# A change to a kernel

A Trainium2 kernel in Tile. Each change is traced through the code before it is run; then its result is given, and at the end why.

## The inputs

From the reference program:

~~~python
D_MODEL = 1024
BATCH = 1
SEQ = 1024
DEPTH = 1
GRID_W = 64
CTX_LEN = 256
S5_WIDTH = 512
S5_GROUP_CH = 16
S5_GROUPS = S5_WIDTH // S5_GROUP_CH
S5_STATE = 64
DT_MIN = 1e-3
DT_MAX = 1e-1
CONV_WIDTH = 512
CONV_K = 3
N_EXPERT_GROUPS = 4
EXPERTS_PER_GROUP = 8
N_EXPERTS = N_EXPERT_GROUPS * EXPERTS_PER_GROUP
EXPERT_FF = 512
TOP_K_IN_GROUP = 2
EXPERT_BLOCK = 128
IN_PROJ_WIDTH = S5_WIDTH + 3 * CONV_WIDTH + 2 * D_MODEL
ALPHA = (2.0 * DEPTH) ** 0.25
BETA = (8.0 * DEPTH) ** -0.25
LN_EPS = 1e-6
POS_BASE = 10000.0
kernel_name = 'hybrid_s5_shortconv_hmoe_prefix_block'
~~~

The reference program's inputs, by name, type and shape:

~~~text
x: float32 [1, 1024, 1024]
c: float32 [1, 1024]
ctx: float32 [1, 256, 1024]
c_ctx: float32 [1024]
w_ada: float32 [1, 1024, 6144]
b_ada: float32 [1, 6144]
w_in: float32 [1, 1024, 4096]
s5_log_dt_f: float32 [1, 32]
s5_a_re_f: float32 [1, 32, 64]
s5_a_im_f: float32 [1, 32, 64]
s5_b_re_f: float32 [1, 32, 64, 16]
s5_b_im_f: float32 [1, 32, 64, 16]
s5_c_re_f: float32 [1, 32, 16, 64]
s5_c_im_f: float32 [1, 32, 16, 64]
s5_log_dt_b: float32 [1, 32]
s5_a_re_b: float32 [1, 32, 64]
s5_a_im_b: float32 [1, 32, 64]
s5_b_re_b: float32 [1, 32, 64, 16]
s5_b_im_b: float32 [1, 32, 64, 16]
s5_c_re_b: float32 [1, 32, 16, 64]
s5_c_im_b: float32 [1, 32, 16, 64]
s5_d: float32 [1, 32, 16]
s5_w_glu_val: float32 [1, 512, 1024]
s5_w_glu_gate: float32 [1, 512, 1024]
conv_w: float32 [1, 3, 512]
conv_w_out: float32 [1, 512, 1024]
w_o: float32 [1, 1024, 1024]
ln1_g: float32 [1, 1024]
ln1_b: float32 [1, 1024]
router_w_group: float32 [1, 1024, 4]
router_b_group: float32 [1, 4]
router_w_expert: float32 [1, 1024, 32]
router_b_expert: float32 [1, 32]
exp_w_gate: float32 [1, 32, 1024, 512]
exp_w_up: float32 [1, 32, 1024, 512]
exp_w_down: float32 [1, 32, 512, 1024]
ln2_g: float32 [1, 1024]
ln2_b: float32 [1, 1024]
~~~

## The kernel

This version passes the check below. Parts that the changes do not touch are left out, as marked.

~~~python
import math
from contextlib import ExitStack
import concourse.bass as bass
import concourse.tile as tile
from concourse import mybir
from concourse.masks import make_identity
from concourse._compat import with_exitstack
F32 = mybir.dt.float32
F32R = mybir.dt.float32r
BF16 = mybir.dt.bfloat16
I32 = mybir.dt.int32
AF = mybir.ActivationFunctionType
ALU = mybir.AluOpType
AX = mybir.AxisListType
PSUM = bass.MemoryType.PSUM
DRAM = bass.MemoryType.DRAM
P = 128
T = 1024
D = 1024
NT = T // P
NK = D // P
NE = 32
FF = 512
NPAIR = 16
CH = 8
NJ = T // CH
NJC = 32
ALPHA = 2.0 ** 0.25
EPS = 1e-6
SLOTS = 128
NB = 8
SHIFT = 64.0
MAGIC = 12582912.0
# ... lines 34 to 41 left out
def block_kernel(ctx: ExitStack, tc: tile.TileContext, I, out):
    nc = tc.nc
    V, S, G, PE = nc.vector, nc.scalar, nc.gpsimd, nc.tensor
    def pool(stack, name, bufs=1, **kw):
        return stack.enter_context(tc.tile_pool(name=name, bufs=bufs, reuse_waits="tile", **kw))
    const = pool(ctx, "const")
    scratch = pool(ctx, "scratch", space=DRAM)
    ld = nc.sync.dma_start
    def dram(name, shape, dtype=F32):
        return scratch.tile(shape, dtype, tag=name, name=name)
    def sb(pl, name, shape, dtype=F32, **kw):
        return pl.tile(shape, dtype, tag=kw.pop("tag", name), name=name, **kw)
# ... lines 54 to 56 left out
    y_d = dram("y_d", [2 * T, D])
# ... lines 58 to 74 left out
    S.activation(sc, sc, AF.Silu)
    def split(hi, lo, src, eng=None):
        S.activation(hi, src, AF.Copy)
        (eng or V).tensor_tensor(lo, src, hi.bitcast(F32), op=ALU.subtract)
    def mm3(ps, a, b, first, last):
        PE.matmul(ps, a[0], b[0], start=first, stop=False)
        PE.matmul(ps, a[0], b[1], start=False, stop=False)
        PE.matmul(ps, a[1], b[0], start=False, stop=last)
    def ln_stats(pl, src):
        st = sb(pl, "st", [P, 2, 6])
        V.bn_stats(st[:, 0, :], src[:, 0:512])
        V.bn_stats(st[:, 1, :], src[:, 512:1024])
        mv = sb(pl, "mv", [P, 2])
        V.bn_aggr(mv, st)
        ve = sb(pl, "ve", [P, 1])
        V.tensor_scalar(ve, mv[:, 1:2], EPS, None, op0=ALU.add)
        rs = sb(pl, "rs", [P, 1])
        G.tensor_tensor(rs, ve, neghalf, op=ALU.pow)
        return mv[:, 0:1], rs
# ... lines 94 to 109 left out
    st1 = ExitStack()
    rawp = pool(st1, "raw", 2)
    lp = pool(st1, "ln", 2)
    wup = pool(st1, "wu")
    ps1 = pool(st1, "ps1", space=PSUM)
    def prep_small(sp):
        sh = [P, 2, NPAIR]
        def t(name):
            return sb(sp, name, sh, bufs=1)
        sa = sb(sp, "sa", [P, 6, NPAIR], bufs=1)
        S.dma_start(sa, I["s5_a"])
        sbm = sb(sp, "sbm", [P, 4, NPAIR, 16], bufs=1)
        S.dma_start(sbm, I["s5_b"])
        are, aim = sa[:, 0:2, :], sa[:, 2:4, :]
        dt, th, kk, mag, sn, cs, t1, t2 = (t(n) for n in ("dt", "th", "kk", "mag", "sn", "cs", "t1", "t2"))
        ki = sb(sp, "ki", sh, I32, bufs=1)
        def exp_to(o, x):
            V.tensor_scalar(x, x, 88.0, -87.0, op0=ALU.min, op1=ALU.max)
            V.tensor_scalar(kk, x, LOG2E, MAGIC, op0=ALU.mult, op1=ALU.add)
            V.tensor_scalar(kk, kk, MAGIC, None, op0=ALU.subtract)
            V.scalar_tensor_tensor(t1, kk, -LN2_HI, x, op0=ALU.mult, op1=ALU.add)
            V.scalar_tensor_tensor(t1, kk, -LN2_LO, t1, op0=ALU.mult, op1=ALU.add)
            V.tensor_scalar(ki, kk, 127.0, None, op0=ALU.add)
            V.tensor_scalar(ki, ki, 23, None, op0=ALU.logical_shift_left)
            V.tensor_scalar(o, t1, 1.0 / 5040, None, op0=ALU.mult)
            for n in (720, 120, 24, 6, 2, 1):
                V.scalar_tensor_tensor(o, o, 1.0 / n, t1, op0=ALU.add, op1=ALU.mult)
            V.scalar_tensor_tensor(o, o, 1.0, ki.bitcast(F32), op0=ALU.add, op1=ALU.mult)
# ... lines 138 to 141 left out
        V.tensor_scalar(kk, th, INV2PI, MAGIC, op0=ALU.mult, op1=ALU.add)
        V.tensor_scalar(kk, kk, MAGIC, None, op0=ALU.subtract)
        for c in (C1, C2, C3):
            V.scalar_tensor_tensor(th, kk, -c, th, op0=ALU.mult, op1=ALU.add)
        V.tensor_scalar(th, th, 0.5, None, op0=ALU.mult)
# ... lines 147 to 149 left out
        for n in range(5, 0, -1):
            sg = -1.0 if n % 2 else 1.0
            V.scalar_tensor_tensor(sn, sn, sg / math.factorial(2 * n + 1), t2, op0=ALU.add, op1=ALU.mult)
            V.scalar_tensor_tensor(cs, cs, sg / math.factorial(2 * n), t2, op0=ALU.add, op1=ALU.mult)
        V.scalar_tensor_tensor(t1, sn, 1.0, th, op0=ALU.add, op1=ALU.mult)
        V.tensor_scalar(cs, cs, 1.0, None, op0=ALU.add)
        V.scalar_tensor_tensor(sn, t1, 2.0, cs, op0=ALU.mult, op1=ALU.mult)
# ... lines 157 to 192 left out
        def bro(ap):
            return ap.unsqueeze(3).to_broadcast([P, 2, NPAIR, 16])
        bre, bim = sbm[:, 0:2], sbm[:, 2:4]
        V.tensor_tensor(bb[:, 0], bro(fr), bre, op=ALU.mult)
        V.tensor_tensor(b1, bro(fi), bim, op=ALU.mult)
        V.tensor_sub(bb[:, 0], bb[:, 0], b1)
        V.tensor_tensor(bb[:, 1], bro(fr), bim, op=ALU.mult)
        V.tensor_tensor(b1, bro(fi), bre, op=ALU.mult)
# ... lines 201 to 207 left out
    def ada_piece(n):
        w = sb(rawp, "raw", [P, NK, 256])
        ld(w, I["w_ada"][n])
        return w
    mt_ps = sb(ps1, "mt", [P, 16, 2])
    def mod_out(q):
        V.scalar_tensor_tensor(modT[:, q, :], mt_ps[:, q, :], 0.0 if q < 8 else 1.0,
                               bT[:, q:q + 1].to_broadcast([P, 2]), op0=ALU.add, op1=ALU.add)
    for x, n in enumerate((0, 4, 1, 5, 2, 6, 3, 7)):
        w = ada_piece(n)
        if x % 3 != 2:
# ... lines 219 to 221 left out
            mrow = sb(lp, "mrow", [2, 256])
            S.activation(mrow, pm, AF.Copy)
            for q in (2 * n, 2 * n + 1):
                PE.transpose(mt_ps[:, q, :], mrow[:, (q - 2 * n) * P:(q - 2 * n + 1) * P], ident[0:2, 0:2])
        else:
            acc = sb(lp, "acc", [P, 2, 256])
            for v in range(2):
# ... lines 229 to 231 left out
            for q in (2 * n, 2 * n + 1):
                for v in range(2):
                    PE.matmul(mt_ps[:, q, v:v + 1], acc[:, v, (q - 2 * n) * P:(q - 2 * n + 1) * P], ones, start=True, stop=True)
        for q in (2 * n, 2 * n + 1):
            mod_out(q)
# ... lines 237 to 240 left out
    def ln_tile(src, off, pos):
        xt = sb(lp, "xt", [P, D])
        ld(xt, src)
        if pos is not None:
            pp = sb(ps1, "tp", [P, 512], bufs=3)
            PE.matmul(pp, sel[:, pos, :], cemb, start=True, stop=True)
            G.tensor_tensor(xt[:, 0:512], xt[:, 0:512], posr, op=ALU.add)
            V.tensor_add(xt[:, 512:1024], xt[:, 512:1024], pp)
# ... lines 249 to 251 left out
        V.tensor_scalar(xn, xt, mu, rs, op0=ALU.subtract, op1=ALU.mult)
        which = 0 if pos is not None else 1
        for q in range(2):
            pt = sb(ps1, "tp", [P, 4, P], bufs=3)
# ... lines 256 to 259 left out
            for z in range(4):
                k = 4 * q + z
                S.activation(tm[:, z, :], pt[:, z, :], AF.Identity,
                             scale=modT[:, 8 + k, which:which + 1], bias=modT[:, k, which:which + 1])
            a, b = hh[:, 4 * q:4 * q + 4, off:off + P], hl[:, 4 * q:4 * q + 4, off:off + P]
            V.tensor_copy(a, tm)
            (G if q else V).tensor_tensor(b, tm, a.bitcast(F32), op=ALU.subtract)
    CO = T - 2 * P
    for j in range(2):
# ... lines 269 to 271 left out
    for i in range(2):
        w = sb(rawp, "raw", [P, 4, 512])
        ld(w, I["w_u"][i])
        for z in range(2):
            split(wuh[:, 4 * i + 2 * z:4 * i + 2 * z + 2], wul[:, 4 * i + 2 * z:4 * i + 2 * z + 2], w[:, 2 * z:2 * z + 2], G)
    for m in range(4):
        pu = sb(ps1, "pu", [P, 512], bufs=2)
        for k in range(NK):
            mm3(pu[:, 0:256], (wuh[:, k, m * P:(m + 1) * P], wul[:, k, m * P:(m + 1) * P]),
                (hh[:, k, CO:T], hl[:, k, CO:T]), k == 0, k == NK - 1)
        ut = sb(lp, "ut", [P, 256], bufs=1)
        S.activation(ut, pu[:, 0:256], AF.Copy)
        ucj = sb(wup, "ucj", [NJC, 8, CH, 16])
        for q in range(2):
# ... lines 286 to 292 left out
        for z in range(8):
            PE.transpose(pt[:, z * NJC:(z + 1) * NJC], ucj[:, z].rearrange("p s c -> p (s c)"), ident[0:NJC, 0:NJC])
        split(uch[:, 8 * m:8 * m + 8], ucl[:, 8 * m:8 * m + 8], pt[:, 0:256].rearrange("p (a b) -> p a b", a=8))
    for i in range(NT):
        ln_tile(I["x"][i], i * P, i)
        pu = sb(ps1, "pu", [P, 512], bufs=2)
        for k in range(NK):
            mm3(pu, (hh[:, k, i * P:(i + 1) * P], hl[:, k, i * P:(i + 1) * P]), (wuh[:, k, :], wul[:, k, :]), k == 0, k == NK - 1)
        S.activation(uj[:, :, i, :], pu.rearrange("p (g c) -> p g c", c=16), AF.Copy)
    st1.close()
    gp = ExitStack()
# ... lines 304 to 307 left out
    def gemm_unit(u):
        w = sb(rawq, "raw", [P, NK, P])
        ld(w, I["w_r"][u])
        wh, wl = sb(wq, "wh", [P, NK, P], F32R), sb(wq, "wl", [P, NK, P], F32R)
        split(wh, wl, w, G)
        pg = [sb(ps2, f"g{n}", [P, 512], bufs=2) for n in range(2)]
        for n in range(2):
            for k in range(NK):
                mm3(pg[n], (wh[:, k, :], wl[:, k, :]), (hh[:, k, n * 512:(n + 1) * 512], hl[:, k, n * 512:(n + 1) * 512]),
                    k == 0, k == NK - 1)
        return pg
    def merge_unit(u):
        pg = gemm_unit(12 + u)
        for n in range(2):
            sg = sb(sgp, "sg", [P, 512])
            S.activation(sg, pg[n], AF.Sigmoid)
            S.dma_start(sig_d[u, :, n * 512:(n + 1) * 512], sg)
    pp = ExitStack()
    sp = pool(pp, "prep")
# ... lines 327 to 334 left out
    QN = 4
    full = [P, QN, CH, 16]
    def cmul(eng, n, q, tab, d, lo, a, b, c_, d_, op_re, op_im):
        sl = slice(QN * q, QN * q + QN)
        def pw(r):
            return tab[:, d, r, sl, lo:lo + CH].unsqueeze(3).to_broadcast(full)
        def mt(ap):
            return ap[:, sl].unsqueeze(2).to_broadcast(full)
        re, im, x, y = (sb(sp, f"c{n}{z}", full) for z in "rixy")
        eng.tensor_tensor(re, pw(0), mt(a), op=ALU.mult)
# ... lines 345 to 348 left out
        eng.tensor_tensor(im, im, y, op=op_im)
        return re, im
    def store(dst, hi, lo):
        for n, s_ in enumerate((hi, lo)):
            ld(dst(n), s_.bitcast(F32))
    def prep_v(q, d):
        tab, lo = (pd, 1) if d == 0 else (pa, 0)
        br, bi = bb[:, 0, d], bb[:, 1, d]
        vv = cmul(V, 0, q, tab, d, lo, br, bi, bi, br, ALU.subtract, ALU.add)
        for r in range(2):
            pt = sb(ps2, "t", [P, 4, P], bufs=4)
            for z in range(4):
                PE.transpose(pt[:, z, :], vv[r][:, z].rearrange("p a b -> p (a b)"), ident)
            svh, svl = sb(sp, "svh", [P, 8, 64], F32R, bufs=2), sb(sp, "svl", [P, 8, 64], F32R, bufs=2)
            split(svh, svl, pt.rearrange("p z (g n) -> p (z g) n", g=2))
            dr = (2 * d + r) * 64
            store(lambda n: w_d[n, 8 * q:8 * q + 8, :, dr:dr + 64].rearrange("g s n -> s g n"), svh, svl)
    def prep_r(q):
        kk = sb(sp, "kk", [32, QN, 17, 16])
        sl = slice(QN * q, QN * q + QN)
        bps = []
        for d in range(2):
# ... lines 371 to 376 left out
        for z in range(QN):
            for n, (d, r) in enumerate(((0, 0), (0, 1), (1, 0), (1, 1))):
                PE.matmul(k0[:, z, :], bps[d][:, r, z, :], (scm[:, d] if r == 0 else ncim[:, d])[:, QN * q + z, :],
                          start=(n == 0), stop=(n == 3))
        dd = sb(sp, "dd", [32, QN, 16])
# ... lines 382 to 384 left out
        for d in range(2):
            tab, lo = (pa, 1) if d == 0 else (pd, 0)
            cr, ci, ni = scm[:, d], scm[:, 2 + d], ncim[:, d]
            rr = cmul(G if d else V, d, q, tab, d, lo, cr, ci, ni, cr, ALU.subtract, ALU.subtract)
            pk = sb(ps2, "t", [P, 4, P], bufs=4)
            for z in range(4):
                for r in range(2):
                    PE.matmul(pk[0:32, z, :], bps[d][:, r, z, :],
                              rr[r][:, z].rearrange("p a b -> p (a b)"), start=(r == 0), stop=(r == 1))
            dst = kk[:, :, 9:17, :] if d == 0 else kk[:, :, 0:8, :]
            S.activation(dst, pk[0:32].rearrange("p a (t c) -> p a t c", t=CH), AF.Copy)
            for r in range(2):
                rh, rl = (sb(sp, f"r{x}", [P, QN, P], F32R, bufs=2) for x in "hl")
                split(rh, rl, rr[r].rearrange("p q a b -> p q (a b)"), G if r else V)
                store(lambda n: r_d[n, sl, :, 2 * d + r, :].rearrange("q p t -> p q t"), rh, rl)
        kh, kl = (sb(sp, f"k{x}", [32, QN, 272], F32R) for x in "hl")
        split(kh, kl, kk.rearrange("p q t c -> p q (t c)"))
        store(lambda n: k_d[n, sl].rearrange("q p x -> p q x"), kh, kl)
    def prep_m():
        for s in range(CH):
            for n in range(2):
                ld(w_d[n, :, s * 16:(s + 1) * 16, 256:384],
                   k_d[n].rearrange("q (h c) x -> (q h) c x", h=2)[:, :, (8 - s) * 16:(16 - s) * 16])
# ... lines 408 to 417 left out
    def s5_in(pr):
# ... lines 419 to 426 left out
        uh, ul = sb(s5w, "uh", [P, 2, P], F32R), sb(s5w, "ul", [P, 2, P], F32R)
        split(uh, ul, pt[:, 0:256].rearrange("p (a b) -> p a b", a=2))
        vj = sb(s5w, "vj", [P, 4, 2, 64])
        vjc = sb(s5w, "vjc", [NJC, 4, 2, 64])
        for h in range(2):
            g = 2 * pr + h
            pv = sb(ps2, "t", [P, 512], bufs=4)
            mm3(pv[:, 0:384], (uh[:, h, :], ul[:, h, :]), (wh[:, h, :], wl[:, h, :]), True, True)
            S.activation(vj[:, :, h, :], pv[:, 0:256].rearrange("p (a b) -> p a b", a=4), AF.Copy)
            V.tensor_copy(uj[:, g].rearrange("p s c -> p (s c)"), pv[:, 256:384])
            pc = sb(ps2, "t", [P, 512], bufs=4)
            mm3(pc[0:NJC, 0:256], (uch[:, g, :], ucl[:, g, :]), (wh[:, h, 0:256], wl[:, h, 0:256]), True, True)
            V.tensor_copy(vjc[:, :, h, :], pc[0:NJC, 0:256].rearrange("p (a b) -> p a b", a=4))
        pv = sb(ps2, "t", [P, 4, P], bufs=4)
# ... lines 441 to 444 left out
        for d in range(2):
            for src, dst, n in ((pv, vs, NJ), (pc, vc, NJC)):
                s_ = src[:, 2 * d:2 * d + 2, :]
                o_ = dst[:, 1:n + 1, :].rearrange("p j (d r q) -> p d r q j", d=2, r=2)[:, d, :, pr, :]
                if n == NJ:
                    S.activation(o_, s_ if d == 0 else s_[:, :, ::-1], AF.Copy)
                else:
                    V.tensor_copy(o_, s_ if d == 0 else s_[:, :, ::-1])
    def scan_step(buf, i):
        cur = buf[:, i, :].rearrange("p (d r q) -> p d r q", d=2, r=2)
        new = buf[:, i + 1, :].rearrange("p (d r q) -> p d r q", d=2, r=2)
        a = sb(s5w, "sa1", [P, 2, 2, NPAIR], bufs=2)
        b = sb(s5w, "sa2", [P, 2, 2, NPAIR], bufs=2)
        V.tensor_tensor(a, cur, ca, op=ALU.mult)
        V.tensor_tensor(b, cur[:, :, ::-1, :], cb, op=ALU.mult)
        V.tensor_tensor(new, new, a, op=ALU.add)
        V.tensor_tensor(new, new, b, op=ALU.add)
    def conv_unit(m):
        z = sb(cvp, "z", [P, T])
        pg = gemm_unit(m)
        for n in range(2):
            S.activation(z[:, n * 512:(n + 1) * 512], pg[n], AF.Copy)
        pg = gemm_unit(8 + m)
        v = sb(cvp, "v", [P, T])
# ... lines 469 to 471 left out
        w0, w1, w2 = (cw[:, q, m:m + 1] for q in range(3))
        S.activation(ac, v, AF.Copy, scale=w1)
        L = T - P
        V.scalar_tensor_tensor(ac[:, P:T], v[:, 0:L], w0, ac[:, P:T], op0=ALU.mult, op1=ALU.add)
        V.scalar_tensor_tensor(ac[:, 0:L], v[:, P:T], w2, ac[:, 0:L], op0=ALU.mult, op1=ALU.add)
        def edge(t_, t0):
            return t_[:, t0 * P:(t0 + 1) * P].rearrange("p (r j) -> p r j", j=8)
        a0, a7, v0, v7 = edge(ac, 0), edge(ac, 7), edge(v, 0), edge(v, 7)
        V.scalar_tensor_tensor(a0[:, :, 1:8], v7[:, :, 0:7], w0, a0[:, :, 1:8], op0=ALU.mult, op1=ALU.add)
        V.scalar_tensor_tensor(a7[:, :, 0:7], v0[:, :, 1:8], w2, a7[:, :, 0:7], op0=ALU.mult, op1=ALU.add)
        pg = gemm_unit(4 + m)
        for n in range(2):
            vb = sb(sgp, "sg", [P, 512])
            V.tensor_mul(vb, pg[n], ac[:, n * 512:(n + 1) * 512])
            S.dma_start(vb_d[m, :, n * 512:(n + 1) * 512], vb)
# ... lines 487 to 514 left out
    def readout(pr):
        r = rpad[pr % 2]
        for h in range(2):
            s_ = slice(64 * h, 64 * h + 64)
            for n in range(2):
                ld(r[s_, n, :, h * P:(h + 1) * P].bitcast(F32), r_d[n, pr, s_])
        sh_, sl_ = sb(rp, "ssh", [P, 4, P], F32R), sb(rp, "ssl", [P, 4, P], F32R)
        for d in range(2):
            src = vs[:, 0:NJ, :].rearrange("p j (d r q) -> p d r q j", d=2, r=2)[:, d, :, pr, :]
            if d == 1:
                src = src[:, :, ::-1]
            split(sh_[:, 2 * d:2 * d + 2], sl_[:, 2 * d:2 * d + 2], src, G)
        py = sb(ps2, "t", [P, 512], bufs=4)[:, 0:256]
        for dr in range(4):
            mm3(py, (sh_[:, dr, :], sl_[:, dr, :]), (r[:, 0, dr, :], r[:, 1, dr, :]), dr == 0, dr == 3)
        yv = uj[:, 2 * pr:2 * pr + 2].rearrange("p g s c -> p (g s c)")
        V.tensor_add(yv, yv, py)
    for m in range(4):
        conv_unit(m)
# ... lines 534 to 545 left out
    for m in range(4):
        for q in range(2):
            pt = sb(ps3, "tp", [P, 4, P], bufs=2)
            for z in range(4):
                PE.transpose(pt[:, z, :], ys[:, m, 4 * q + z, :], ident)
            split(yh[:, m, q * 512:(q + 1) * 512], yl[:, m, q * 512:(q + 1) * 512], pt.rearrange("p a b -> p (a b)"))
    ph3.close()
    mid.close()
    late = pool(ctx, "late")
    g2 = sb(late, "g2b", [P, D])
    lg = sb(late, "lg", [P, NT, 36])
    tbs = sb(late, "tbs", [P, NE, NB, 4], I32)
    nbi = sb(late, "nbi", [P, NE], I32)
    nbm = sb(late, "nbm", [P, 1], I32)
    mg = ExitStack()
# ... lines 561 to 566 left out
    ps4 = pool(ph4, "ps4", space=PSUM)
    fill = sb(gt, "fill", [P, NE * NB, 4], I32, bufs=1)
    G.memset(fill, -1)
    G.memset(fill[:, :, 2:4], 0)
    ld(tab_d, fill.rearrange("p a b -> p (a b)"))
    def ada_rest(q):
        w = sb(gt, "aw", [P, NK, 256], bufs=1)
        ld(w, I["w_ada"][8 + q])
        acc = sb(gt, "acc", [P, 256])
        V.tensor_scalar(acc, w[:, 0, :], sc[:, 0, 0:1], None, op0=ALU.mult)
        for k in range(1, NK):
            V.scalar_tensor_tensor(acc, w[:, k, :], sc[:, k, 0:1], acc, op0=ALU.mult, op1=ALU.add)
        pb = sb(ps4, "ab", [1, 256])
        PE.matmul(pb, ones, acc, start=True, stop=True)
        br, mr = sb(gt, "br", [1, 256]), sb(gt, "mr", [1, 256])
        ld(br, I["b_ada"][0:1, 2048 + q * 256:2048 + (q + 1) * 256])
        V.tensor_add(mr, pb, br)
        ld(mod_d[q // 4:q // 4 + 1, (q % 4) * 256:(q % 4 + 1) * 256], mr)
    vh, vl = sb(vp, "vh", [P, 4, T], F32R), sb(vp, "vl", [P, 4, T], F32R)
    for m in range(4):
        vb = sb(gt, "vb", [P, T])
        ld(vb, vb_d[m])
        split(vh[:, m], vl[:, m], vb, G)
    for m in range(NK):
        ws = []
        for x, nm in enumerate(("w_val", "w_gate", "w_cout")):
            w = sb(gw, "gr", [P, 4, P], bufs=3)
            ld(w, I[nm][m])
            a, b = sb(gw, f"wh{x}", [P, 4, P], F32R), sb(gw, f"wl{x}", [P, 4, P], F32R)
            split(a, b, w, G)
            ws.append((a, b))
        for n in range(2):
            c = slice(n * 512, (n + 1) * 512)
            sga, sgb = sb(gt, "sga", [P, 512]), sb(gt, "sgb", [P, 512])
            ld(sga, sig_d[m, :, c])
            ld(sgb, sig_d[8 + m, :, c])
            po, pv, pg = (sb(ps4, t_, [P, 512], bufs=2) for t_ in ("po", "pv", "pg"))
            for ps_, (a, b), (rh, rl) in ((po, ws[2], (vh, vl)), (pg, ws[1], (yh, yl)), (pv, ws[0], (yh, yl))):
                for k in range(4):
                    mm3(ps_, (a[:, k, :], b[:, k, :]), (rh[:, k, c], rl[:, k, c]), k == 0, k == 3)
            sgm = sb(gt, "sgm", [P, 512])
            S.activation(sgm, pg, AF.Sigmoid)
            G.tensor_tensor(sgm, sgm, sga, op=ALU.mult)
            V.tensor_mul(sgb, po, sgb)
            V.tensor_mul(sga, pv, sgm)
            V.tensor_add(sga, sga, sgb)
            split(mh[:, m, c], ml[:, m, c], sga)
        ada_rest(2 * m)
        ada_rest(2 * m + 1)
    ph4.close()
    yo.close()
    POOL_LO = (5,)
    ph5 = ExitStack()
    op = pool(ph5, "wo", side="right")
    o2 = pool(ph5, "o2", 2, side="right")
    q1 = pool(ph5, "rq", side="right")
    ps5 = pool(ph5, "ps5", space=PSUM)
    woh, wol = sb(op, "woh", [P, NK, D], F32R), sb(op, "wol", [P, NK, D], F32R)
    for i in range(NK):
        w = sb(o2, "ow", [P, D])
        ld(w, I["w_o"][i])
        split(woh[:, i], wol[:, i], w, G if i % 2 else V)
    bc = {}
    for n, nm in enumerate(("g1", "sh2", "sc2")):
        bc[nm] = sb(op, nm, [P, D])
        ld(bc[nm], mod_d[n].partition_broadcast(P))
    V.tensor_scalar(bc["sc2"], bc["sc2"], 1.0, None, op0=ALU.add)
    ld(g2, mod_d[3].partition_broadcast(P))
    l1g, l1b = sb(op, "l1g", [P, D]), sb(op, "l1b", [P, D])
    ld(l1g, I["ln1_g"].partition_broadcast(P))
    ld(l1b, I["ln1_b"].partition_broadcast(P))
    rw = sb(op, "rw", [P, NK, 36])
    ld(rw, I["w_rt"])
    rb = sb(op, "rb", [P, 36])
    ld(rb, I["b_rt"].partition_broadcast(P))
    ii = sb(q1, "ii", [P, P], I32)
    G.iota(ii, [[1, P]], base=0, channel_multiplier=0)
    iota = sb(q1, "iota", [P, P])
    V.tensor_copy(iota, ii)
    i64 = sb(q1, "i64", [P, 8])
    V.tensor_scalar(i64, iota[:, 0:8], -SHIFT, None, op0=ALU.add)
    ent = sb(q1, "ent", [P, NT, 2, 4], I32)
    G.memset(ent, 0)
    G.iota(ent[:, :, :, 0], [[P, NT], [0, 2]], base=0, channel_multiplier=1)
    G.iota(ent[:, :, :, 1], [[P, NT], [T, 2]], base=0, channel_multiplier=1)
    pid = sb(q1, "pid", [P, 1], I32)
    G.iota(pid, [[0, 1]], base=0, channel_multiplier=1)
    pidf = sb(q1, "pidf", [P, 1])
    V.tensor_copy(pidf, pid)
    lt = sb(q1, "lt", [P, P], BF16)
    V.tensor_scalar(lt, iota, pidf, None, op0=ALU.is_gt)
    onb = sb(q1, "onb", [P, P], BF16)
    V.memset(onb, 1.0)
    mb = sb(q1, "mb", [P, NT, NE], BF16)
    slot = sb(q1, "slot", [P, NT, 2], I32)
    tab_rows = tab_d.rearrange("s (r f) -> (s r) f", f=4)
    def route(i0, n):
        def t(name, *w):
            full_ = sb(q1, name, [P, 4] + list(w))
            return full_[:, 0:n]
        def bro(ap, w):
            return ap.to_broadcast([P, n, w])
        def first_max(vals, w, mx, oh, tmp, idx):
            io = i64[:, 0:w].unsqueeze(1).to_broadcast([P, n, w])
            V.tensor_reduce(mx, vals, axis=AX.X, op=ALU.max)
            V.tensor_tensor(tmp, vals, bro(mx, w), op=ALU.is_equal)
            V.scalar_tensor_tensor(tmp, tmp, -SHIFT, io, op0=ALU.mult, op1=ALU.add)
            V.tensor_reduce(idx, tmp, axis=AX.X, op=ALU.min)
            V.tensor_scalar(idx, idx, SHIFT, None, op0=ALU.add)
            V.tensor_tensor(oh, io, bro(idx, w), op=ALU.is_equal)
        ts = slice(i0, i0 + n)
        gl, el = lg[:, ts, 0:4], lg[:, ts, 4:36]
        gm, gi, go, gt_ = t("gm", 1), t("gi", 1), t("go", 4), t("gt", 4)
        first_max(gl, 4, gm, go, gt_, gi)
        ge, gs = t("ge", 4), t("gs", 1)
        V.tensor_tensor(ge, gl, bro(gm, 4), op=ALU.subtract)
# ... lines 683 to 687 left out
        V.tensor_reduce(em, es, axis=AX.X, op=ALU.max)
        V.tensor_tensor(ep, es, bro(em, 8), op=ALU.subtract)
        S.activation(ep, ep, AF.Exp)
        V.tensor_reduce(gs, ge, axis=AX.X, op=ALU.add)
        V.reciprocal(gs, gs)
        V.tensor_reduce(sm, ep, axis=AX.X, op=ALU.add)
        V.reciprocal(sm, sm)
        V.tensor_tensor(ep, ep, bro(sm, 8), op=ALU.mult)
# ... lines 696 to 700 left out
        k2 = t("k2", 2, 32)
        for x, o_ in enumerate((o1, o2_)):
            V.tensor_tensor(k2[:, :, x].rearrange("p n (g e) -> p n g e", g=4), go.unsqueeze(3).to_broadcast([P, n, 4, 8]),
                            o_.unsqueeze(2).to_broadcast([P, n, 4, 8]), op=ALU.mult)
        V.tensor_tensor(mb[:, ts], k2[:, :, 0], k2[:, :, 1], op=ALU.add)
        pr = sb(ps5, "rt", [P, NT, NE])
        for i in range(n):
            PE.matmul(pr[:, i, :], lt, mb[:, i0 + i, :], start=True, stop=(i0 + i == 0))
            for j in range(i0 + i):
                PE.matmul(pr[:, i, :], onb, mb[:, j, :], start=False, stop=(j == i0 + i - 1))
        ws = t("ws", 1)
        V.tensor_add(ws, m1, m2)
        V.reciprocal(ws, ws)
        V.tensor_mul(ws, ws, gs)
        wv = ent.bitcast(F32)
        for x, m_ in enumerate((m1, m2)):
            V.tensor_mul(wv[:, ts, x, 2:3], m_, ws)
        g64, bs, ps_, bk = t("g64", 1), t("bs", 2), t("ps", 2), t("bk", 2)
        V.tensor_scalar(g64, gi, 64.0, 72.0 * SHIFT, op0=ALU.mult, op1=ALU.add)
        V.scalar_tensor_tensor(bs, id2, 8.0, bro(g64, 2), op0=ALU.mult, op1=ALU.add)
        V.tensor_tensor(k2, k2, pr[:, 0:n].unsqueeze(2).to_broadcast([P, n, 2, NE]), op=ALU.mult)
        V.tensor_reduce(ps_, k2, axis=AX.X, op=ALU.add)
        V.tensor_scalar(bk, ps_, 1.0 / SLOTS, -63.5 / SLOTS, op0=ALU.mult, op1=ALU.add)
        V.tensor_scalar(bk, bk, MAGIC, None, op0=ALU.add)
        V.tensor_scalar(bk, bk, MAGIC, None, op0=ALU.subtract)
        V.scalar_tensor_tensor(bs, ps_, float(NE * NB), bs, op0=ALU.mult, op1=ALU.add)
        V.scalar_tensor_tensor(slot[:, ts], bk, 1.0 - SLOTS * NE * NB, bs, op0=ALU.mult, op1=ALU.add)
        for i in range(i0, i0 + n):
            for x in range(2):
                G.indirect_dma_start(out=tab_rows, out_offset=bass.IndirectOffsetOnAxis(ap=slot[:, i, x:x + 1], axis=0),
                                     in_=ent[:, i, x, :], in_offset=None, bounds_check=SLOTS * NE * NB - 1, oob_is_err=False)
    def affine(dst, src, mu, rs, gain, bias, eng):
        V.scalar_tensor_tensor(dst, src, mu, gain, op0=ALU.subtract, op1=ALU.mult)
        if eng is V:
            V.scalar_tensor_tensor(dst, dst, rs, bias, op0=ALU.mult, op1=ALU.add)
        else:
            S.activation(dst, dst, AF.Copy, scale=rs)
            G.tensor_tensor(dst, dst, bias, op=ALU.add)
    for i in range(NT):
        eng = G if i < NT - 1 else V
        xa = sb(o2, "xa", [P, D])
        ld(xa, xs_d[i])
        pm = [sb(ps5, f"pm{n}", [P, 512], bufs=2) for n in range(2)]
        for k in range(NK):
            for n in range(2):
                mm3(pm[n], (mh[:, k, i * P:(i + 1) * P], ml[:, k, i * P:(i + 1) * P]),
                    (woh[:, k, n * 512:(n + 1) * 512], wol[:, k, n * 512:(n + 1) * 512]), k == 0, k == NK - 1)
        tt = sb(o2, "tt", [P, D], bufs=1)
        for n in range(2):
            c = slice(n * 512, (n + 1) * 512)
            V.tensor_mul(tt[:, c], pm[n], bc["g1"][:, c])
            V.scalar_tensor_tensor(tt[:, c], xa[:, c], ALPHA, tt[:, c], op0=ALU.mult, op1=ALU.add)
        mu, rs = ln_stats(o2, tt)
        x1 = sb(o2, "x1", [P, D])
        affine(x1, tt, mu, rs, l1g, l1b, eng)
        ld(x1_d[i], x1)
        mu, rs = ln_stats(o2, x1)
        h2 = sb(o2, "h2", [P, D])
        affine(h2, x1, mu, rs, bc["sc2"], bc["sh2"], eng)
        ld(h2_d[i * P:(i + 1) * P, :], h2)
        ht = sb(o2, "ht", [P, NK, P], bufs=1)
        for q in range(2):
            pt = sb(ps5, "tp", [P, 4, P], bufs=2)
            for z in range(4):
                PE.transpose(pt[:, z, :], h2[:, (4 * q + z) * P:(4 * q + z + 1) * P], ident)
            S.activation(ht[:, 4 * q:4 * q + 4], pt, AF.Copy)
        pl = sb(ps5, "pl", [P, 36], bufs=1)
        for k in range(NK):
            PE.matmul(pl, ht[:, k, :], rw[:, k, :], start=(k == 0), stop=(k == NK - 1))
        V.tensor_add(lg[:, i, :], pl, rb)
        for a, n in ((0, 4), (4, 3), (7, 1)):
            if i == a + n - 1:
                route(a, n)
    pc = sb(ps5, "rt", [P, NT, NE])
    for i in range(NT):
        PE.matmul(pc[:, 0, :], onb, mb[:, i, :], start=(i == 0), stop=(i == NT - 1))
    V.tensor_scalar(nbi, pc[:, 0, :], 127.0, None, op0=ALU.add)
    V.tensor_scalar(nbi, nbi, 7, None, op0=ALU.logical_shift_right)
    V.tensor_reduce(nbm, nbi, axis=AX.X, op=ALU.max)
    ld(tbs.rearrange("p e b f -> p (e b f)"), tab_d)
    ph5.close()
    mg.close()
    mo = ExitStack()
    psm = pool(mo, "psm", space=PSUM)
    HB, RB = 7, 5
    raw = pool(mo, "mraw", RB)
    hip, lop = pool(mo, "mhi", HB), pool(mo, "mlo", HB)
    xgp = pool(mo, "xg")
    wk = pool(mo, "wk")
    xgs = [sb(xgp, f"xg{i}", [P, D]) for i in range(2)]
    xo = sb(xgp, "xo", [P, D])
    for x in xgs + [xo]:
        G.memset(x, 0.0)
    RAW, SP = {}, {}
    order = []
    for e in range(NE + 1):
        order += [(e, 0), (e, 1), (e - 1, 4), (e - 1, 5), (e, 2), (e, 3)]
    order = [x for x in order if 0 <= x[0] < NE]
    ahead = iter(order)
    def dma_w():
        x = next(ahead, None)
        if x is not None:
            RAW[x] = sb(raw, "raw", [P, 2048])
            ld(RAW[x], I["w_exp"][x[0], x[1]])
    def spl(e, i, refill=True):
        if e < NE:
            a, b = sb(hip, "hi", [P, 2048], F32R), sb(lop, "lo", [P, 2048], F32R)
            split(a, b, RAW.pop((e, i)), G if i in POOL_LO else V)
            SP[e, i] = (a, b)
            if refill:
                dma_w()
    def piece(e, i, k, n):
        w = n * k
        return tuple(t_[:, w:w + n] for t_ in SP[e, i])
    def gather(xg, e, b):
        if e < NE:
            G.indirect_dma_start(out=xg, out_offset=None, in_=h2_d,
                                 in_offset=bass.IndirectOffsetOnAxis(ap=tbs[:, e, b, 0:1], axis=0),
                                 bounds_check=T - 1, oob_is_err=False)
    def xhalf(xg, q, nm="x"):
        xh, xl = sb(wk, f"{nm}h{q}", [P, 4, P], F32R), sb(wk, f"{nm}l{q}", [P, 4, P], F32R)
        pt = sb(psm, "tp", [P, 4, P], bufs=2)
        for z in range(4):
            PE.transpose(pt[:, z, :], xg[:, (4 * q + z) * P:(4 * q + z + 1) * P], ident)
        split(xh, xl, pt)
        return xh, xl
    def half(e, q, xs, pgu):
        for ps_, o in zip(pgu, (0, 1)):
            for z in range(4):
                mm3(ps_, (xs[0][:, z, :], xs[1][:, z, :]), piece(e, 2 * q + o, z, FF), q == 0 and z == 0, q == 1 and z == 3)
    def act(pgu, nm="sg"):
        sg = sb(wk, nm, [P, FF])
        S.activation(sg, pgu[0], AF.Silu)
        V.tensor_mul(sg, sg, pgu[1])
        return sg
    def hsplit(hf, nm="h"):
        a, b = sb(wk, nm + "h", [P, 4, P], F32R), sb(wk, nm + "l", [P, 4, P], F32R)
        pt = sb(psm, "tp", [P, 4, P], bufs=2)
        for k in range(4):
            PE.transpose(pt[:, k, :], hf[:, k * P:(k + 1) * P], ident)
        split(a, b, pt)
        return a, b
    def ybanks():
        return [sb(psm, f"y{n}", [P, 512]) for n in range(2)]
    def down(e, hs):
        py = ybanks()
        for k in range(4):
            w = piece(e, 4 + k // 2, k % 2, D)
            for n in range(2):
                c = slice(n * 512, (n + 1) * 512)
                mm3(py[n], (hs[0][:, k, :], hs[1][:, k, :]), (w[0][:, c], w[1][:, c]), k == 0, k == 3)
        return py
    def emit(py, e, b):
        yt = sb(wk, "yt", [P, D])
        for n in range(2):
            S.activation(yt[:, n * 512:(n + 1) * 512], py[n], AF.Copy, scale=tbs[:, e, b, 2:3].bitcast(F32))
        G.tensor_tensor(yt, yt, g2, op=ALU.mult)
        G.indirect_dma_start(out=y_d, out_offset=bass.IndirectOffsetOnAxis(ap=tbs[:, e, b, 1:2], axis=0),
                             in_=yt, in_offset=None, bounds_check=2 * T - 1, oob_is_err=False)
    def second(e):
        pgu = ybanks()
        for q, xs in enumerate([xhalf(xo, q, "o") for q in range(2)]):
            half(e, q, xs, pgu)
        return act(pgu, "so")
    def third(e):
        emit(down(e, hsplit(sgo, "p")), e, 1)
    def more(e):
        sh = sb(wk, "shift", [P, NB - 2, 4], I32)
        V.tensor_copy(sh, tbs[:, e, 2:NB, :])
        V.tensor_copy(tbs[:, e, 1:NB - 1, :], sh)
        gather(xo, e, 1)
        emit(down(e, hsplit(second(e), "p")), e, 1)
    def load_nb(ap):
        return nc.values_load(ap, min_val=0, max_val=NB)
    ms = ExitStack()
    ms.enter_context(tc.manual_schedule())
    for i in range(RB):
        dma_w()
    gather(xgs[0], 0, 0)
    gather(xgs[1], 1, 0)
    gather(xo, 0, 1)
    sgo = sb(wk, "so", [P, FF])
    spl(0, 0)
    XA = xhalf(xgs[0], 0)
    XB = xhalf(xgs[0], 1)
    spl(0, 1)
    def new_gu():
        return sb(psm, "g", [P, FF], bufs=2), sb(psm, "u", [P, FF], bufs=2)
    GU = new_gu()
    half(0, 0, XA, GU)
    gather(xgs[0], 2, 0)
    spl(0, 2)
    spl(0, 3)
    XL = []
    for e in range(NE):
        nxt = e + 1 < NE
        nb = load_nb(nbi[0:1, e:e + 1])
        if nxt:
            XA = xhalf(xgs[(e + 1) % 2], 0)
        half(e, 1, XB, GU)
        spl(e + 1, 0)
        spl(e + 1, 1)
        sg = act(GU)
        spl(e, 4)
        with tc.If(nb > 1):
            sgo = second(e)
        gather(xo, e + 1, 1)
        if nxt:
            XB = xhalf(xgs[(e + 1) % 2], 1)
            GU = new_gu()
            half(e + 1, 0, XA, GU)
        gather(xgs[(e + 1) % 2], e + 3, 0)
        spl(e, 5)
        hs = hsplit(sg)
        spl(e + 1, 2)
        py = down(e, hs)
        spl(e + 1, 3)
        emit(py, e, 0)
        with tc.If(nb > 1):
            third(e)
    nbx = load_nb(nbm[0:1, :])
    with tc.If(nbx > 2):
        for e in range(NE):
            nb = load_nb(nbi[0:1, e:e + 1])
            with tc.If(nb > 2):
                for i in range(6):
                    RAW[e, i] = sb(raw, "raw", [P, 2048])
                    ld(RAW[e, i], I["w_exp"][e, i])
                    spl(e, i, False)
                with tc.For_i(2, nb, 1):
                    more(e)
    for i in range(4):
        t_ = sb(raw, "raw", [P, 2, D])
        ld(t_, x1_d[2 * i:2 * i + 2].rearrange("t p d -> p t d"))
        XL.append(t_)
    ms.close()
    l2 = sb(raw, "raw", [P, 2, D])
    ld(l2[:, 0], I["ln2_g"].partition_broadcast(P))
    ld(l2[:, 1], I["ln2_b"].partition_broadcast(P))
    yv = y_d.rearrange("(k t p) d -> t p k d", k=2, p=P)
    for i in range(NT):
        yt = sb(hip, "hi", [P, 2, D])
        ld(yt, yv[i])
        xa = XL[i // 2][:, i % 2]
        V.scalar_tensor_tensor(xa, xa, ALPHA, yt[:, 0], op0=ALU.mult, op1=ALU.add)
        V.tensor_add(xa, xa, yt[:, 1])
        mu, rs = ln_stats(wk, xa)
        affine(xa, xa, mu, rs, l2[:, 0], l2[:, 1], G if i % 2 == 0 and i < 6 else V)
        S.dma_start(out[i], xa)
    mo.close()
def _layout(inputs):
    import numpy as np
    f = {k: np.asarray(v) for k, v in inputs.items()}
    c = np.ascontiguousarray
    o = {}
    o["x"] = c(f["x"][0].reshape(NJ, CH, D).transpose(1, 0, 2))
    o["ctx"] = c(f["ctx"][0].reshape(NJC, CH, D).transpose(1, 0, 2).reshape(2, P, D))
    o["cvec"] = c(np.stack([f["c"][0].reshape(NK, P), f["c_ctx"].reshape(NK, P)], -1).transpose(1, 0, 2))
    o["w_ada"] = c(f["w_ada"][0].reshape(NK, P, 24, 256).transpose(2, 1, 0, 3))
    o["b_ada"] = c(f["b_ada"])
    o["b_adaT"] = c(f["b_ada"][0, :2048].reshape(16, P).T)
    w = f["w_in"][0]
    o["w_u"] = c(w[:, :512].reshape(2, 4, P, 512).transpose(0, 2, 1, 3))
    o["w_r"] = c(w[:, 512:].reshape(NK, P, 28, P).transpose(2, 1, 0, 3))
    def hn(a):
        return a.reshape((NPAIR, P) + a.shape[2:]).swapaxes(0, 1)
    a = []
    for nm in ("s5_a_re", "s5_a_im"):
        a += [hn(f[f"{nm}_{d}"][0]) for d in "fb"]
    a += [hn(np.repeat(f[f"s5_log_dt_{d}"][0][:, None], 64, 1)) for d in "fb"]
    o["s5_a"] = c(np.stack(a, 1))
    o["s5_b"] = c(np.stack([hn(f[f"s5_b_{r}_{d}"][0]) for r in ("re", "im") for d in "fb"], 1))
    o["s5_c"] = c(np.stack([hn(f[f"s5_c_{r}_{d}"][0].transpose(0, 2, 1)) for r in ("re", "im") for d in "fb"], 1))
    o["s5_d"] = c(f["s5_d"][0].reshape(NPAIR, 32).T)
    o["conv_w"] = c(f["conv_w"][0].reshape(3, 4, P).transpose(2, 0, 1))
    for n, k in (("w_val", "s5_w_glu_val"), ("w_gate", "s5_w_glu_gate"), ("w_cout", "conv_w_out")):
        o[n] = c(f[k][0].reshape(4, P, NK, P).transpose(2, 1, 0, 3))
    o["w_o"] = c(f["w_o"][0].reshape(NK, P, D))
    for n in ("ln1_g", "ln1_b", "ln2_g", "ln2_b"):
        o[n] = c(f[n][0])
    o["w_rt"] = c(np.concatenate([f["router_w_group"][0], f["router_w_expert"][0]], 1).reshape(NK, P, 36).transpose(1, 0, 2))
    o["b_rt"] = c(np.concatenate([f["router_b_group"][0], f["router_b_expert"][0]]))
    ex = np.empty((NE, 6, P, 2048), f["exp_w_gate"].dtype)
    for x, n in enumerate(("exp_w_gate", "exp_w_up")):
        ex[:, x:4:2] = f[n][0].reshape(NE, 2, 4, P, FF).transpose(0, 1, 3, 2, 4).reshape(NE, 2, P, 2048)
    ex[:, 4:6] = f["exp_w_down"][0].reshape(NE, 2, 2, P, D).transpose(0, 1, 3, 2, 4).reshape(NE, 2, P, 2048)
    o["w_exp"] = ex
    q = D // 4
    omega = (1.0 / (np.float32(10000.0) ** (np.arange(q, dtype=np.float32) / np.float32(q)))).astype(np.float32)
    r = np.arange(16, dtype=np.float32)[:, None] * omega
    cl = np.arange(64, dtype=np.float32)[:, None] * omega
# ... lines 992 to 997 left out
    o["eye"] = np.concatenate([np.eye(16, dtype=np.float32)] * 2)
    return o
def _build(nc, arrays):
    I = {n: nc.dram_tensor(f"in_{n}", a.shape, mybir.dt.from_np(a.dtype), kind="ExternalInput").ap()
         for n, a in arrays.items()}
    out = nc.dram_tensor("out_0", (NT, P, D), F32, kind="ExternalOutput").ap()
    with tile.TileContext(nc) as tc:
        block_kernel(tc, I, out)
def kernel(**inputs):
    import numpy as np
    import concourse.bacc as _bacc
    from concourse.bass_utils import run_bass_kernel_spmd as _run
    arrays = _layout(inputs)
    nc = _bacc.Bacc("TRN2", target_bir_lowering=False, num_devices=1)
    _build(nc, arrays)
    r = _run(nc, [{f"in_{n}": a for n, a in arrays.items()}], core_ids=[0])
    o = r.results[0]["out_0"]
    return np.ascontiguousarray(o.transpose(1, 0, 2)).reshape(1, T, D)
~~~

## The check

Each version is built for the chip and then run in the instruction-level simulator with its race detector on. The run must end, and the outputs must be finite and agree with the reference within bounds. A version can fail by a data race, a semaphore race, a deadlock, NaN or inf, wrong values, a read of memory that it has not written, or a refusal by the build. The simulator fills memory that was never written with NaN and refuses most reads of bytes that still belong to an earlier tile. Tile gives a tile its slot at its first write; tiles of one tag take their slots in the order in which the code first writes them, while other ready work may be reordered; a deadlock over slots is found when the kernel is built.

## Change 1, to the kernel above

~~~diff
--- before.py
+++ after.py
@@ -615,7 +615,7 @@
         ada_rest(2 * m + 1)
     ph4.close()
     yo.close()
-    POOL_LO = (5,)
+    POOL_LO = ((1, 1), (3, 1), (4, 1), (5, 1))
     ph5 = ExitStack()
     op = pool(ph5, "wo", side="right")
     o2 = pool(ph5, "o2", 2, side="right")
@@ -782,7 +782,7 @@
     mg.close()
     mo = ExitStack()
     psm = pool(mo, "psm", space=PSUM)
-    HB, RB = 7, 5
+    HB, RB = 14, 5
     raw = pool(mo, "mraw", RB)
     hip, lop = pool(mo, "mhi", HB), pool(mo, "mlo", HB)
     xgp = pool(mo, "xg")
@@ -802,16 +802,20 @@
         if x is not None:
             RAW[x] = sb(raw, "raw", [P, 2048])
             ld(RAW[x], I["w_exp"][x[0], x[1]])
-    def spl(e, i, refill=True):
-        if e < NE:
-            a, b = sb(hip, "hi", [P, 2048], F32R), sb(lop, "lo", [P, 2048], F32R)
-            split(a, b, RAW.pop((e, i)), G if i in POOL_LO else V)
-            SP[e, i] = (a, b)
+    def spl(e, i, parts=(0, 1), refill=True):
+        if e >= NE:
+            return
+        for n in parts:
+            a, b = sb(hip, "hi", [P, D], F32R), sb(lop, "lo", [P, D], F32R)
+            split(a, b, RAW[e, i][:, n * D:(n + 1) * D], G if (i, n) in POOL_LO else V)
+            SP[e, i, n] = (a, b)
+        if 1 in parts:
+            del RAW[e, i]
             if refill:
                 dma_w()
     def piece(e, i, k, n):
-        w = n * k
-        return tuple(t_[:, w:w + n] for t_ in SP[e, i])
+        z, w = n * k // D, n * k % D
+        return tuple(t_[:, w:w + n] for t_ in SP[e, i, z])
     def gather(xg, e, b):
         if e < NE:
             G.indirect_dma_start(out=xg, out_offset=None, in_=h2_d,
@@ -824,10 +828,12 @@
             PE.transpose(pt[:, z, :], xg[:, (4 * q + z) * P:(4 * q + z + 1) * P], ident)
         split(xh, xl, pt)
         return xh, xl
+    def part(e, q, o, xs, ps_):
+        for z in range(4):
+            mm3(ps_, (xs[0][:, z, :], xs[1][:, z, :]), piece(e, 2 * q + o, z, FF), q == 0 and z == 0, q == 1 and z == 3)
     def half(e, q, xs, pgu):
-        for ps_, o in zip(pgu, (0, 1)):
-            for z in range(4):
-                mm3(ps_, (xs[0][:, z, :], xs[1][:, z, :]), piece(e, 2 * q + o, z, FF), q == 0 and z == 0, q == 1 and z == 3)
+        for o in range(2):
+            part(e, q, o, xs, pgu[o])
     def act(pgu, nm="sg"):
         sg = sb(wk, nm, [P, FF])
         S.activation(sg, pgu[0], AF.Silu)
@@ -840,38 +846,36 @@
             PE.transpose(pt[:, k, :], hf[:, k * P:(k + 1) * P], ident)
         split(a, b, pt)
         return a, b
-    def ybanks():
-        return [sb(psm, f"y{n}", [P, 512]) for n in range(2)]
-    def down(e, hs):
-        py = ybanks()
+    def down(e, hs, py):
         for k in range(4):
             w = piece(e, 4 + k // 2, k % 2, D)
             for n in range(2):
                 c = slice(n * 512, (n + 1) * 512)
                 mm3(py[n], (hs[0][:, k, :], hs[1][:, k, :]), (w[0][:, c], w[1][:, c]), k == 0, k == 3)
-        return py
     def emit(py, e, b):
         yt = sb(wk, "yt", [P, D])
         for n in range(2):
-            S.activation(yt[:, n * 512:(n + 1) * 512], py[n], AF.Copy, scale=tbs[:, e, b, 2:3].bitcast(F32))
-        G.tensor_tensor(yt, yt, g2, op=ALU.mult)
+            c = slice(n * 512, (n + 1) * 512)
+            V.scalar_tensor_tensor(yt[:, c], py[n], tbs[:, e, b, 2:3].bitcast(F32), g2[:, c], op0=ALU.mult, op1=ALU.mult)
         G.indirect_dma_start(out=y_d, out_offset=bass.IndirectOffsetOnAxis(ap=tbs[:, e, b, 1:2], axis=0),
                              in_=yt, in_offset=None, bounds_check=2 * T - 1, oob_is_err=False)
     def second(e):
-        pgu = ybanks()
         for q, xs in enumerate([xhalf(xo, q, "o") for q in range(2)]):
-            half(e, q, xs, pgu)
-        return act(pgu, "so")
-    def third(e):
-        emit(down(e, hsplit(sgo, "p")), e, 1)
+            half(e, q, xs, ybank)
+        return act(ybank, "so")
+    def third(e, sgo, banks):
+        down(e, hsplit(sgo), banks)
+        emit(banks, e, 1)
     def more(e):
         sh = sb(wk, "shift", [P, NB - 2, 4], I32)
         V.tensor_copy(sh, tbs[:, e, 2:NB, :])
         V.tensor_copy(tbs[:, e, 1:NB - 1, :], sh)
         gather(xo, e, 1)
-        emit(down(e, hsplit(second(e), "p")), e, 1)
+        third(e, second(e), GU[0])
     def load_nb(ap):
         return nc.values_load(ap, min_val=0, max_val=NB)
+    GU = [[sb(psm, f"{x}{i}", [P, FF]) for x in "gu"] for i in range(2)]
+    ybank = [sb(psm, f"y{n}", [P, 512]) for n in range(2)]
     ms = ExitStack()
     ms.enter_context(tc.manual_schedule())
     for i in range(RB):
@@ -879,15 +883,12 @@
     gather(xgs[0], 0, 0)
     gather(xgs[1], 1, 0)
     gather(xo, 0, 1)
-    sgo = sb(wk, "so", [P, FF])
     spl(0, 0)
     XA = xhalf(xgs[0], 0)
     XB = xhalf(xgs[0], 1)
     spl(0, 1)
-    def new_gu():
-        return sb(psm, "g", [P, FF], bufs=2), sb(psm, "u", [P, FF], bufs=2)
-    GU = new_gu()
-    half(0, 0, XA, GU)
+    half(0, 0, XA, GU[0])
+    XA = xhalf(xgs[1], 0)
     gather(xgs[0], 2, 0)
     spl(0, 2)
     spl(0, 3)
@@ -895,29 +896,31 @@
     for e in range(NE):
         nxt = e + 1 < NE
         nb = load_nb(nbi[0:1, e:e + 1])
-        if nxt:
-            XA = xhalf(xgs[(e + 1) % 2], 0)
-        half(e, 1, XB, GU)
+        gu_, gn = GU[e % 2], GU[(e + 1) % 2]
+        half(e, 1, XB, gu_)
         spl(e + 1, 0)
-        spl(e + 1, 1)
-        sg = act(GU)
-        spl(e, 4)
         with tc.If(nb > 1):
             sgo = second(e)
+        sg = act(gu_)
         gather(xo, e + 1, 1)
+        spl(e + 1, 1)
+        if nxt:
+            part(e + 1, 0, 0, XA, gn[0])
+        hs = hsplit(sg)
+        spl(e, 4)
         if nxt:
             XB = xhalf(xgs[(e + 1) % 2], 1)
-            GU = new_gu()
-            half(e + 1, 0, XA, GU)
-        gather(xgs[(e + 1) % 2], e + 3, 0)
+            gather(xgs[(e + 1) % 2], e + 3, 0)
+            part(e + 1, 0, 1, XA, gn[1])
         spl(e, 5)
-        hs = hsplit(sg)
+        down(e, hs, ybank)
+        if e + 2 < NE:
+            XA = xhalf(xgs[e % 2], 0)
         spl(e + 1, 2)
-        py = down(e, hs)
+        with tc.If(nb > 1):
+            third(e, sgo, gu_)
+        emit(ybank, e, 0)
         spl(e + 1, 3)
-        emit(py, e, 0)
-        with tc.If(nb > 1):
-            third(e)
     nbx = load_nb(nbm[0:1, :])
     with tc.If(nbx > 2):
         for e in range(NE):
@@ -926,7 +929,7 @@
                 for i in range(6):
                     RAW[e, i] = sb(raw, "raw", [P, 2048])
                     ld(RAW[e, i], I["w_exp"][e, i])
-                    spl(e, i, False)
+                    spl(e, i, refill=False)
                 with tc.For_i(2, nb, 1):
                     more(e)
     for i in range(4):
@@ -937,13 +940,13 @@
     l2 = sb(raw, "raw", [P, 2, D])
     ld(l2[:, 0], I["ln2_g"].partition_broadcast(P))
     ld(l2[:, 1], I["ln2_b"].partition_broadcast(P))
-    yv = y_d.rearrange("(k t p) d -> t p k d", k=2, p=P)
     for i in range(NT):
-        yt = sb(hip, "hi", [P, 2, D])
-        ld(yt, yv[i])
+        ys_ = [sb(pl_, nm, [P, D]) for pl_, nm in ((hip, "hi"), (lop, "lo"))]
+        for n, y in enumerate(ys_):
+            ld(y, y_d[n * T + i * P:n * T + (i + 1) * P, :])
         xa = XL[i // 2][:, i % 2]
-        V.scalar_tensor_tensor(xa, xa, ALPHA, yt[:, 0], op0=ALU.mult, op1=ALU.add)
-        V.tensor_add(xa, xa, yt[:, 1])
+        V.scalar_tensor_tensor(xa, xa, ALPHA, ys_[0], op0=ALU.mult, op1=ALU.add)
+        V.tensor_add(xa, xa, ys_[1])
         mu, rs = ln_stats(wk, xa)
         affine(xa, xa, mu, rs, l2[:, 0], l2[:, 1], G if i % 2 == 0 and i < 6 else V)
         S.dma_start(out[i], xa)
~~~

### Trace

**Step 1. The diff, hunk by hunk.**
- `POOL_LO` becomes pairs (piece, half). It is read only in `spl`.
- `HB` goes from 7 to 14 for tags "hi" and "lo".
- `spl` writes [P, 1024] tiles keyed `SP[e, i, n]`. `RAW` is deleted after half 1. `piece` picks half and offset.
- `part` is split out of `half`.
- `ybanks()` goes, and `down` takes its banks. `emit` moves to VectorE. `third` takes `sgo` and banks and uses tags "hh"/"hl". `more` uses `GU[0]`.
- `GU` (g0, u0, g1, u1) and `ybank` (y0, y1) become single long-lived PSUM tiles.
- Prologue: the unwritten `sgo` tile goes, and `XA` for expert 1 is made early.
- The loop body is reordered.
- `spl(e, i, refill=False)` is now a keyword call.
- Tail: `y_d` is read in two DMAs, into a "hi" and a "lo" tile.

**Step 2. Space.** "hi" was 7 × 8 KiB and is now 14 × 4 KiB, so 56 KiB both ways; "lo" likewise. "ph" and "pl" (2 KiB each) leave `wk`, and nothing is added. PSUM: tp × 2, g0, u0, g1, u1, y0, y1 give 8 banks of 2 KiB. The Trainium skill's PSUM page gives 8 banks per partition, so this is exactly full, as were tp 2 + g 2 + u 2 + y0 + y1 before.

**Step 3. Do the `piece` indices hit the right halves?** With n = 512, k = 0..3: n·k = 0, 512, 1024, 1536, so (z, w) = (0,0), (0,512), (1,0), (1,512), each slice 512 wide inside a 1024 tile. With n = 1024, k = 0, 1: (0,0), (1,0), full width. Those are the same columns as the old 2048-wide slices. `spl` fills half n from `RAW[e, i][:, n*D:(n+1)*D]`. Consistent.

**Step 4. Is every RAW present when split?** The `order` list starts (0,0),(0,1),(0,2),(0,3),(1,0),(1,1),(0,4),(0,5),(1,2),(1,3). The splits run (0,0),(0,1),(0,2),(0,3), then in trip 0 (1,0),(1,1),(0,4),(0,5),(1,2),(1,3): the same sequence. Five loads are ahead, and each finished split calls `dma_w()` once, after both halves have read the raw tile, so the slot the new load needs depends only on earlier instructions. In trip 31 `spl(32, …)` returns at once, and (31,4),(31,5) come from the e = 32 entries of `order`.

**Step 5. Can the 14 half slots deadlock?** Count pieces of two halves. At the start of trip e, (e,0..3) are live: 4. `spl(e + 1, 0)` makes 5. `second(e)` is then the last reader of (e,0..3). `spl(e + 1, 1)`, `spl(e, 4)` and `spl(e, 5)` give (e+1,0),(e+1,1),(e,4),(e,5): 4. `spl(e + 1, 2)` makes 5; `third(e)` is the last reader of (e,4),(e,5); `spl(e + 1, 3)` follows. The peak is 5 of 7.

Under the stricter rule that a tile takes the slot of the one 7 pieces earlier: (2,1) replaces (1,0), whose last reader `second(1)` now precedes it. (1,4) replaces (1,1), also done. (0,5) replaces (0,0), last read by `second(0)`; (2,2) replaces (0,5), last read by `third(0)`. No wait points forward. In the overflow branch, 12 halves fit 14 slots, and the previous expert's are all read before the next expert.

**Step 6. Are XA, XB and xgs the right experts?** Prologue: xgs[0] holds expert 0 and is read by both halves before `gather(xgs[0], 2, 0)`. The early `XA = xhalf(xgs[1], 0)` rewrites xh0/xl0 after `half(0, 0, XA, GU[0])` read them.
- Trip 0: `half(0, 1, XB)`; `part(1, 0, 0, XA)`; XB from xgs[1]; then `gather(xgs[1], 3, 0)`, both halves of expert 1 having been read; `part(1, 0, 1, XA)`; then XA from xgs[0], holding expert 2.
- Trip 1: XB from xgs[0] (expert 2), gather 4 into it, XA from xgs[1] (expert 3).
- Trip 30: `part(31, …)`; XA is skipped since 32 is not below NE.
- Trip 31: `half(31, 1, XB, GU[1])`, and no part.

`wk` has one buffer, and every new xh/xl follows the old one's last reader in the code.

**Step 7. Do the weights exist before each matmul?** `part(e+1, 0, 0)` needs (e+1,0), split before it. `part(e+1, 0, 1)` needs (e+1,1), split after the If and before it. `half(e, 1)` needs (e,2),(e,3), split in the previous trip or the prologue. `down` needs (e,4),(e,5), both earlier. Every key has its writer above.

**Step 8. Does an open accumulation lose its bank?** `gn` is started by `part` with q = 0 and finished by `half(e+1, 1)` in the next trip. Between, the code writes `ybank` (`down`) and `gu_` (`third`), which are other banks, plus tp. `third(e, sgo, gu_)` overwrites gu_ after `act(gu_)` read it; `part(e+2, …)` later restarts it with start=True, after `emit` in `third` has read it. Since a `first_mm` clears one whole bank, as the Trainium skill's PSUM page says, the separation by bank is what protects gn. `second(e)` writes ybank after `emit(ybank, e-1, 0)`, and `act(ybank, "so")` reads it before `down`. In `more` both sets are finished and free.

**Step 9. Conditional tiles.** sgo is written in one `If(nb > 1)` and read in another with the same nb; Python binds the name in every trip. "hh"/"hl" are now shared with the If: hs is last read by `down`, before `third`, and the next `hsplit(sg)` comes after. Could a skipped If lose a wait? Slots of tp and yt were already shared across these Ifs, and Tile generates the semaphores itself; no manual wait was removed. y0/y1 may first be written inside `second(0)`; the old y tiles also met that branch first. How the builder merges clocks over a skipped branch is not in the printed lines.

**Step 10. `emit` on VectorE.** In0 is PSUM, in1 is `g2[:, c]` in SBUF, and the scalar is a [P, 1] SBUF pointer. Only one tensor comes from PSUM, which the Trainium skill's PSUM page allows; it caps VectorE at one PSUM tensor input. The product (py·w)·g2 has the old order. The Pool scatter now reads yt written by VectorE, a tracked dependency. `third` scatters before the main `emit`, and the destination rows differ per (token, choice), so the swapped order changes no value. The second yt waits for the first scatter's read.

**Step 11. xo.** `gather(xo, e + 1, 1)` still follows `second(e)`, the reader of the old rows; rows out of bounds keep finite contents from `G.memset(x, 0.0)`.

**Step 12. Tail.** The old view (k t p) gives row k·1024 + i·128 + p, equal to `y_d[n * T + i * P : …]` with n = k. Both tiles are [P, 1024], matching the DMA. Raw slots: 4 XL + l2 = 5.

**Step 13. Weighing.** No place ended in a fault. The riskiest new access is `third(e, sgo, gu_)` writing the gate/up banks inside a conditional, while the next expert accumulates; `gu_, gn = GU[e % 2], GU[(e + 1) % 2]` closes it, with `sg = act(gu_)` ahead of it. The remaining doubt is the builder's treatment of long-lived PSUM tiles used inside and outside Ifs. The forecast is a pass.

Verdict before the run: it passes the check (chance of passing: 85 in 100).

### Result

The version passed the check.

## Why change 1 passed

A near version deadlocked:

~~~text
DeadlockException: Deadlock detected!
Tile raw_24503 (needed by I-24504, InstDMACopy from kernel.py::946) is waiting for a slot of tag 'raw' (without tag= or offset=, a tile's tag is its name) of pool 'mraw' (bufs=5); all of that tag's slots are held by raw_24491, raw_24493, raw_24495, raw_24497, raw_24500.
If the tiles on a line above must be live at the same time, raise bufs= for their tag or give some of them another tag.
  line 1015, in kernel: _build(nc, arrays)
  line 1007, in _build: with tile.TileContext(nc) as tc:
~~~

From that version to this one:

~~~diff
--- before.py
+++ after.py
@@ -941,11 +941,11 @@
     ld(l2[:, 0], I["ln2_g"].partition_broadcast(P))
     ld(l2[:, 1], I["ln2_b"].partition_broadcast(P))
-    yv = y_d.rearrange("(k t p) d -> t p k d", k=2, p=P)
     for i in range(NT):
-        yt = sb(raw, "raw", [P, 2, D])
-        ld(yt, yv[i])
+        ys_ = [sb(pl_, nm, [P, D]) for pl_, nm in ((hip, "hi"), (lop, "lo"))]
+        for n, y in enumerate(ys_):
+            ld(y, y_d[n * T + i * P:n * T + (i + 1) * P, :])
         xa = XL[i // 2][:, i % 2]
-        V.scalar_tensor_tensor(xa, xa, ALPHA, yt[:, 0], op0=ALU.mult, op1=ALU.add)
-        V.tensor_add(xa, xa, yt[:, 1])
+        V.scalar_tensor_tensor(xa, xa, ALPHA, ys_[0], op0=ALU.mult, op1=ALU.add)
+        V.tensor_add(xa, xa, ys_[1])
         mu, rs = ln_stats(wk, xa)
         affine(xa, xa, mu, rs, l2[:, 0], l2[:, 1], G if i % 2 == 0 and i < 6 else V)
~~~

The place easiest to break is the tail's use of tag "raw", which has `RB = 5` slots. Four tiles hold the `XL` rows and `l2` holds the fifth. All five are live when the final loop starts: `l2` is read in every trip of it, and each `XL[i // 2]` in two of its trips, `XL[3]` up to the last.

The near version's `yt = sb(raw, "raw", [P, 2, D])` therefore asks for a sixth slot. Its message shows that: `raw_24503` waits while `raw_24491`, `raw_24493`, `raw_24495`, `raw_24497` and `raw_24500` hold all five slots, likely the four `XL` tiles and `l2`. Their later readers sit behind the waiting tile's load, so no slot can be freed.

In this version `ys_` takes one [P, D] tile from `hip` and one from `lop`, and nothing more from "raw". Those pools have 14 slots each, and the expert weights in them have no reader left.

The halves read `y_d` at `n * T + i * P`, the same rows the old view gave. Keeping a [P, 2, D] tile under "hi" would, by Tile's rule that a slot is sized to the largest tile of its tag, double those slots (not run).

The message gives the full tag and its five holders; that they are the `XL` tiles and `l2` is read from the code.

On a chip. No chip run of this version is shown, and a pass in the simulator leaves that open.

The trace in hindsight. The forecast was right. Step 12 decided it: "Raw slots: 4 XL + l2 = 5" is exactly the full tag on which the near version stuck, and step 1 notes that the y tiles are "hi" and "lo". It does not spell out that a sixth "raw" tile would deadlock. The recounts hold: 14 × 4 KiB = 56 KiB, 8 PSUM banks, a peak of 5 of 7 pieces, the same load and split order. The closing doubt about long-lived PSUM tiles inside and outside Ifs is settled only for this build and simulator run; the printed text does not say which branches that run took."}

To carry over. When a change moves tiles between pools or halves a tag's tile size, count the tiles of each tag still live at the kernel's tail against its slots, including the ones held to the last loop trip.
